# A change to a kernel

A Trainium2 kernel in Tile. Each change is traced through the code before it is run; then its result is given, and at the end why.

## The inputs

From the reference program:

~~~python
D_MODEL = 1024
BATCH = 1
SEQ = 256
DEPTH = 4
N_MIXERS = 4
N_HEADS = 8
HEAD_DIM = D_MODEL // N_HEADS
D_FF = 4 * D_MODEL
ROPE_THETA = 10000.0
NORM_EPS = 1e-6
NEG_INF = -1e30
NSA_KV_GROUPS = 2
NSA_HEADS_PER_GROUP = N_HEADS // NSA_KV_GROUPS
NSA_CMP_BLOCK = 32
NSA_CMP_STRIDE = 16
NSA_SEL_BLOCK = 64
NSA_SEL_TOPK = 16
NSA_WINDOW = 512
NSA_QBLOCK = 64
NSA_FORCE_BONUS = 1000.0
NSA_IN_DIM = N_HEADS * HEAD_DIM + 6 * NSA_KV_GROUPS * HEAD_DIM + 3 * N_HEADS
SB_QBLOCK = 128
CONV_WIDTH = 31
MOBA_BLOCK = 256
MOBA_TOPK = 3
MOBA_QBLOCK = 32
N_NSA = (DEPTH + 3) // 4
N_SB = (DEPTH + 2) // 4
N_CONV = (DEPTH + 1) // 4
N_MOBA = DEPTH // 4
kernel_name = 'hybrid_nsa_stickbreak_conformer_moba_trunk'
_drawn_inputs = setup_inputs
def setup_inputs(seed: int = 0) -> dict:
    key = jax.random.key(seed)
    keys = iter(jax.random.split(key, 32))
    def w(shape, fan_in):
        return jax.random.normal(next(keys), shape, jnp.float32) * (fan_in ** -0.5)
    def gain(shape):
        return 1.0 + 0.05 * jax.random.normal(next(keys), shape, jnp.float32)
    def small(shape, s):
        return s * jax.random.normal(next(keys), shape, jnp.float32)
    D, DH, L = D_MODEL, HEAD_DIM, NSA_CMP_BLOCK
    return {
        'x': jax.random.normal(next(keys), (BATCH, SEQ, D), jnp.float32),
        'attn_norm': gain((DEPTH, D)),
        'mlp_norm': gain((DEPTH, D)),
        'mlp_w_up': w((DEPTH, D, D_FF), D),
        'mlp_w_down': w((DEPTH, D_FF, D), D_FF),
        'nsa_w_in': w((N_NSA, D, NSA_IN_DIM), D),
        'nsa_q_norm': gain((N_NSA, DH)),
        'nsa_k_norm': gain((N_NSA, 3, DH)),
        'nsa_cmp_pos': small((N_NSA, 2, L, DH), 0.1),
        'nsa_w_cmp': w((N_NSA, 2, L, DH, DH), L * DH),
        'nsa_w_out': w((N_NSA, N_HEADS * DH, D), N_HEADS * DH),
        'sb_w_in': w((N_SB, D, 3 * N_HEADS * DH), D),
        'sb_w_out': w((N_SB, N_HEADS * DH, D), N_HEADS * DH),
        'conv_w_in': w((N_CONV, D, 2 * D), D),
        'conv_dw_w': w((N_CONV, CONV_WIDTH, D), CONV_WIDTH),
        'conv_dw_b': small((N_CONV, D), 0.02),
        'conv_ln_g': gain((N_CONV, D)),
        'conv_ln_b': small((N_CONV, D), 0.02),
        'conv_w_out': w((N_CONV, D, D), D),
        'moba_w_in': w((N_MOBA, D, 3 * N_HEADS * DH), D),
        'moba_q_norm': gain((N_MOBA, DH)),
        'moba_k_norm': gain((N_MOBA, DH)),
        'moba_w_out': w((N_MOBA, N_HEADS * DH, D), N_HEADS * DH),
    }
def setup_inputs(seed=0):
    import zlib
    import numpy as np
    out = dict(_drawn_inputs(seed))
    spreads = {}
    factors = {'nsa_q_norm': 3.948,
     'nsa_k_norm': 4.259,
     'conv_dw_b': 4.145,
     'conv_ln_g': 3.298,
     'conv_ln_b': 8.0,
     'moba_q_norm': 8.0,
     'moba_k_norm': 8.0}
    for name, (base, spread) in spreads.items():
        noise = np.random.default_rng([zlib.crc32(name.encode()), seed]).standard_normal(out[name].shape)
        drawn = base * np.exp(spread * noise) if base else spread * noise
        out[name] = __import__('jax').numpy.asarray(drawn.astype(out[name].dtype))
    for name, factor in factors.items():
        out[name] = (out[name] * factor).astype(out[name].dtype)
    return out
~~~

## The kernel

This version passes the check below. Parts that the changes do not touch are left out, as marked.

~~~python
import math
from contextlib import ExitStack
import numpy as np
import concourse.bass as bass
import concourse.tile as tile
from concourse import mybir
from concourse._compat import with_exitstack
F32 = mybir.dt.float32
F32R = mybir.dt.float32r
AF = mybir.ActivationFunctionType
ALU = mybir.AluOpType
AX = mybir.AxisListType
P = 128
S = 256
D = 1024
NT = S // P
KT = D // P
DFF = 4096
NH = 8
DH = 128
EPS = 1e-6
SCALE = DH ** -0.5
NEG = -1e30
CW = 31
NEG_SUM = -1e20
HU = 144
CONV_PLAN = (
# ... lines 28 to 30 left out
    (("stack", 3),),
    (("stack", 4), ("fetch", 0)),
    (("stack", 5), ("fetch", 1), ("pe", 0), ("taps", 4)),
    (("stack", 6), ("fetch", 2), ("pe", 1), ("taps", 5), ("pe", 2), ("taps", 6), ("split", 0)),
    (("stack", 7), ("fetch", 3), ("rows", 0), ("rows", 1), ("pe", 3), ("taps", 7), ("pe", 4), ("rows", 2), ("rows", 3),
     ("pe", 5), ("split", 1), ("pe", 6), ("rows", 4), ("rows", 5), ("pe", 7), ("rows", 6), ("rows", 7)),
)
FILL = 11
EARLY = 2
LATE = 8
STEPS = ((0, 1), (1, 1), (2, 2), (4, 2), (6, 2))
TURNS = (6,)
UNITS = ((4, 0), (4, 1)) + tuple((h, t) for t in range(2) for h in range(5, 8))
M1 = 3
LAG = 1
UPF = 2
FIRST = 4
NSA_CHUNKS = (
# ... lines 49 to 55 left out
NSA_BASE = {"q": 0, "kc": 1024, "vc": 1280, "ks": 1536, "vs": 1792, "kw": 2048, "vw": 2304, "gates": 2560}
# ... lines 57 to 59 left out
def trunk(ctx: ExitStack, tc: tile.TileContext, A: dict, out: bass.AP):
    nc = tc.nc
    const = ctx.enter_context(tc.tile_pool(name="const", bufs=1))
    rawp = ctx.enter_context(tc.tile_pool(name="rawp", bufs=3))
    hlp = ctx.enter_context(tc.tile_pool(name="hlp", bufs=8))
    act = ctx.enter_context(tc.tile_pool(name="act", bufs=2))
    sm = ctx.enter_context(tc.tile_pool(name="sm", bufs=4))
    ps = ctx.enter_context(tc.tile_pool(name="ps", bufs=2, space=bass.MemoryType.PSUM))
    def bank(tag, name):
        return ps.tile([P, 512], F32, tag=tag, bufs=4 if tag == "B" else 2, name=name)
    def start_norm(i):
        n = Norm()
        n.g = gains[:, i]
        n.xT = act.tile([P, KT, 2, NT, P], F32R, tag="aT", name="xT")
        n.s2 = act.tile([P, S], F32, tag="s2", name="s2")
        return n
    def split(hi, lo, src):
        a = nc.scalar.copy(hi, src)
        return a, nc.vector.tensor_sub(lo, src, hi.bitcast(F32))
    def prep(n, m):
        gain_split(n, m)
        squares(n, m)
    def gain_split(n, m):
        hi = n.xT[:, m, 0].rearrange("p t c -> p (t c)")
        lo = n.xT[:, m, 1].rearrange("p t c -> p (t c)")
        nc.scalar.mul(hi, xr[:, m], n.g[:, m:m + 1])
        nc.vector.scalar_tensor_tensor(lo, xr[:, m], n.g[:, m:m + 1], hi.bitcast(F32), op0=ALU.mult, op1=ALU.subtract)
    def squares(n, m):
        if m == 0:
            nc.scalar.activation(n.s2, xr[:, m], AF.Square)
        else:
            sq = act.tile([P, S], F32, tag="sq", name="sq")
            nc.scalar.activation(sq, xr[:, m], AF.Square)
            nc.vector.tensor_add(n.s2, n.s2, sq)
    def token_stats(n, tag):
        o = bank(tag, "ms")
        for t in range(NT):
            nc.tensor.matmul(o[:, 2 * t:2 * t + 2], lhsT=n.s2[:, t * P:(t + 1) * P], rhs=mean[:, 0:2], start=t == 0,
                             stop=t == NT - 1, skip_group_check=True)
        n.me = sm.tile([P, NT], F32, tag="nme", name="nme")
        nc.vector.tensor_scalar(n.me, o[:, 0:2 * NT].rearrange("p (t c) -> p t c", c=2)[:, :, 0], EPS, None,
                                op0=ALU.add)
    def finish(m, o, n):
        nc.vector.tensor_add(xr[:, m], xr[:, m], o)
        prep(n, m)
    def rstd(n):
        r = sm.tile([P, NT], F32, tag="rstd", name="rstd")
        nc.gpsimd.tensor_tensor(r, n.me, nhalf[:, :NT], op=ALU.pow)
        return [r[:, t:t + 1] for t in range(NT)]
    def broadcast_rows(dst, cols, tag):
        o = bank(tag, "bc")
        for t in range(NT):
            nc.tensor.matmul(o[:, t * P:(t + 1) * P], lhsT=cols[t].to_broadcast([P, P]), rhs=ident, start=t == 0,
                             stop=t == NT - 1, skip_group_check=True)
        if dst is None:
            return o
        nc.scalar.copy(dst, o[:, :S])
    def piece(src, n, parts, before=None, raw=None):
        w = n // parts
        loaded = raw is not None
        if not loaded:
            raw = rawp.tile([P, 2048], F32, tag="raw", name="raw")
        if before is None and not loaded:
            nc.sync.dma_start(raw[:, :n], src)
        got = []
        for i in range(parts):
            wh = hlp.tile([P, 1024], F32R, tag="wh", name="wh")
            wl = hlp.tile([P, 1024], F32R, tag="wl", name="wl")
            r = raw[:, i * w:(i + 1) * w]
            if before is None:
                nc.scalar.copy(wh[:, :w], r)
                nc.vector.tensor_sub(wl[:, :w], r, wh[:, :w].bitcast(F32))
            else:
                for k in range(2):
                    h = slice(k * w // 2, (k + 1) * w // 2)
                    go = before()
                    nc.sync.dma_start(r[:, h], src[:, i * w + h.start:i * w + h.stop])
                    go()
                    nc.scalar.copy(wh[:, h], r[:, h])
                    nc.vector.tensor_sub(wl[:, h], r[:, h], wh[:, h].bitcast(F32))
            got.append((wh, wl))
        return got
    def col_chunk(w, off, width, before=None, halves=(0, 1), raw=None):
        views = []
        for half in halves:
            n = 4 * width
            for wh, wl in piece(w[:, off + half * n:off + (half + 1) * n], n, 2, before, None if half else raw):
                for k in range(2):
                    views.append((wh[:, k * width:(k + 1) * width], wl[:, k * width:(k + 1) * width]))
        return views
    waiting = []
    def flush():
        while waiting:
            waiting.pop(0)()
    def mm3(o, aT, kt, t, w, first, last):
        wh, wl = w
        nc.tensor.matmul(o, lhsT=aT[:, kt, 0, t, :], rhs=wh, start=first, stop=False)
        nc.tensor.matmul(o, lhsT=aT[:, kt, 0, t, :], rhs=wl, start=False, stop=False)
        nc.tensor.matmul(o, lhsT=aT[:, kt, 1, t, :], rhs=wh, start=False, stop=last)
    def proj(aT, views, width, tags):
        os_ = [bank(tag, "proj") for tag in tags]
        for kt in range(KT):
            if kt in TURNS and waiting:
                waiting.pop(0)()
            for t in range(NT):
                mm3(os_[t][:, :width], aT, kt, t, views[kt], kt == 0, kt == KT - 1)
        return os_
    def proj_T(aT, v, fs):
        os_ = [bank("B", "projT") for f in fs]
        for kt in range(KT):
            for part, width in enumerate((2 * S, S)):
                rhs = aT[:, kt] if part == 0 else aT[:, kt, 0]
                for o, f in zip(os_, fs):
                    nc.tensor.matmul(o[:, :width], lhsT=v[kt][part][:, f * P:(f + 1) * P], rhs=rhs,
                                     start=kt == 0 and part == 0, stop=kt == KT - 1 and part == 1)
        return os_
    def mm3_T(o, w, aT, kt, first, last):
        wh, wl = w
        nc.tensor.matmul(o, lhsT=wh, rhs=aT[:, kt, 0], start=first, stop=False, skip_group_check=True)
        nc.tensor.matmul(o, lhsT=wh, rhs=aT[:, kt, 1], start=False, stop=False, skip_group_check=True)
        nc.tensor.matmul(o, lhsT=wl, rhs=aT[:, kt, 0], start=False, stop=last, skip_group_check=True)
    class Acc:
        def __init__(self):
            self.b = {}
        def add(self, m, w, aT, kt, first, last):
            if m // 2 not in self.b:
                self.b[m // 2] = bank("AC"[m // 4], f"acc{m // 2}")
            fs = slice(m * P, (m + 1) * P)
            mm3_T(self.tile(m), (w[0][:, fs], w[1][:, fs]), aT, kt, first and m % 2 == 0, last)
        def tile(self, m):
            return self.b[m // 2][:, (m % 2) * S:(m % 2 + 1) * S]
    class Out:
        def __init__(self, aT, w, n, early=4):
            self.aT, self.n = aT, n
            self.w, self.src, self.raws = [], w, {}
            self.acc = Acc()
            if early:
                self.load(range(early))
        def load(self, parts):
            for i in parts:
                self.w += piece(self.src[:, i * 2048:(i + 1) * 2048], 2048, 2, raw=self.raws.get(i))
        def fetch(self, i, eng):
            self.raws[i] = rawp.tile([P, 2048], F32, tag="raw", name="raw")
            eng.dma_start(self.raws[i], self.src[:, i * 2048:(i + 1) * 2048])
        def go(self, kts, ms):
            last = KT - 1 in kts
            pairs = [(m, kt) for m in ms for kt in kts] if last else [(m, kt) for kt in kts for m in ms]
            for m, kt in pairs:
                self.acc.add(m, self.w[kt], self.aT, kt, kt == 0, kt == KT - 1)
                if kt == KT - 1:
                    finish(m, self.acc.tile(m), self.n)
    def mlp(i, n, nxt_i, side=None, raw=None):
        with tc.tile_pool(name=f"mlp{i}", bufs=2) as mp:
# ... lines 213 to 217 left out
            rinv = sm.tile([P, NT], F32, tag="rinv", name="rinv")
            if final:
                xs = [mp.tile([P, D], F32, tag=f"xs{t}", bufs=1, name=f"xs{t}") for t in range(NT)]
            def stats():
                token_stats(n, "B")
                nc.vector.reciprocal(rinv, n.me)
                if final:
                    for t in range(NT):
                        for c in range(2):
                            pt = bank("B", "xt")
                            for k in range(4):
                                nc.tensor.transpose(pt[:, k * P:(k + 1) * P], xr[:, 4 * c + k, t * P:(t + 1) * P],
                                                    ident)
                            nc.scalar.copy(xs[t][:, c * 512:(c + 1) * 512], pt)
            def add(t, h):
                y = mp.tile([P, 512], F32, tag="y", name="y")
                moved = nc.scalar.mul(y, rows[t, h], rinv[:, t:t + 1])
                def go():
                    pt = bank("A", "yT")
                    for k in range(4):
                        nc.tensor.transpose(pt[:, k * P:(k + 1) * P], y[:, k * P:(k + 1) * P], ident)
                    x = xr[:, 4 * h:4 * h + 4, t * P:(t + 1) * P]
                    nc.vector.tensor_add(x, x, pt.rearrange("p (a b) -> p a b", b=P))
                    if t == NT - 1:
                        for k in range(4):
                            gain_split(nxt, 4 * h + k)
                waiting.append(go)
                return moved
            def up(j):
                v = col_chunk(A[f"up{i}"], j * 4096, 512, raw=None if j else raw)
                s = mp.tile([P, 4, S], F32, tag="s", name="s")
                os_ = []
                for f in range(4):
# ... lines 251 to 253 left out
                    b = mp.tile([P, S], F32, tag="b", name="b")
                    nc.scalar.copy(b, o[:, S:])
                    nc.vector.tensor_add(s[:, f], o[:, :S], b)
                q = mp.tile([P, 4, S], F32, tag="q", name="q")
                nc.vector.scalar_tensor_tensor(q, s, 0.0, s, op0=ALU.max, op1=ALU.mult)
                u = mp.tile([P, 4, 2, NT, P], F32R, tag="u", name="u")
# ... lines 260 to 300 left out
    def gain_tables(eng, G, tabs, gains, gsw, n):
        st = rawp.tile([P, 2048], F32, tag="raw", name="tabs")
        g = st[:, :2 * n * DH].rearrange("p (i n d) -> p i n d", i=2, n=n)
        for i, a in enumerate((gains, gsw)):
            nc.sync.dma_start(g[:, i], bass.AP(tensor=a.tensor, offset=a.offset, ap=[[0, P], [DH, n], [1, DH]]))
        cs = st[:, 1024:].rearrange("p (t q i d) -> p t q i d", t=NT, q=2, i=2)
        nc.sync.dma_start(cs, tabs)
        for t in range(NT):
            for i in range(2):
                eng.tensor_tensor(G[:, t, i, 0], g[:, i, 0], cs[:, t, 0, i], op=ALU.mult)
                eng.tensor_tensor(G[:, t, i, 1:], g[:, i, 1:],
                                        cs[:, t, 1, i][:, None, :].to_broadcast([P, n - 1, DH]), op=ALU.mult)
    def swapped(a, nh):
        return bass.AP(tensor=a.tensor, offset=a.offset + 64, ap=[a.ap[0], [DH, nh], [-64, 2], [1, 64]])
    def head_sum(pool, v, nh, me, ss):
        sq = pool.tile([P, 4, DH], F32, tag="t2", bufs=3, name="sq")
        nc.scalar.activation(sq[:, :nh], v, AF.Square)
        nc.vector.tensor_reduce(ss, sq[:, :nh], axis=AX.X, op=ALU.add)
        nc.vector.tensor_scalar(ss, ss, me, None, op0=ALU.add)
    def head_scale(pool, v, nh, me, dst):
        ss = sm.tile([P, 4], F32, tag="ss", name="ss")
        head_sum(pool, v, nh, me, ss[:, :nh])
        nc.gpsimd.tensor_tensor(dst, ss[:, :nh], nhalf[:, :nh], op=ALU.pow)
    def head_scales(pool, os_, nh, he, joint=True):
        ss = sm.tile([P, NT, 4], F32, tag="ss2", name="ss2")
        got = []
        for t in range(NT):
            head_sum(pool, os_[t][:, :nh * DH].rearrange("p (h d) -> p h d", d=DH), nh, he[t], ss[:, t, :nh])
            if not joint:
                r = sm.tile([P, 4], F32, tag="rs", name="rs")
                nc.gpsimd.tensor_tensor(r[:, :nh], ss[:, t, :nh], nhalf[:, :nh], op=ALU.pow)
                got.append(r)
        if joint:
            rs = sm.tile([P, NT, 4], F32, tag="rs8", name="rs8")
# ... lines 335 to 338 left out
    def rope(pool, src, nh, g1, g2, shape4=None):
        m1 = pool.tile([P, 4, DH], F32, tag="m1", bufs=M1, name="m1")
        m2 = pool.tile([P, 4, DH], F32, tag="t2", bufs=3, name="m2")
# ... lines 342 to 355 left out
    def normed(pool, src, nh, rs):
        v = src.rearrange("p (h d) -> p h d", d=DH)
        qn = pool.tile([P, 4 * DH], F32, tag="t2", bufs=3, name="qn")
        nc.vector.tensor_tensor(qn[:, :nh * DH].rearrange("p (h d) -> p h d", d=DH), v,
                                rs[:, :nh, None].to_broadcast([P, nh, DH]), op=ALU.mult)
        return qn[:, :nh * DH]
    def head_eps(n):
        got = []
        for t in range(NT):
            e = sm.tile([P, 1], F32, tag="heps", name="heps")
            nc.vector.tensor_scalar(e, n.me[:, t:t + 1], DH * EPS, None, op0=ALU.mult)
            got.append(e)
        return got
    def nsa(n, first):
        aT = n.xT
        nxt = start_norm(4)
        with tc.tile_pool(name="nsa", bufs=1) as sp:
            G = sp.tile([P, NT, 2, 4, DH], F32, name="G")
            mks = sp.tile([P, 256], F32, name="mks")
            mk = sp.tile([P, 256], F32R, name="mk")
            diag2 = mk[:, None, :P].to_broadcast([P, 2, P])
            posT = sp.tile([P, 2, 32], F32, name="posT")
            qT = sp.tile([P, NH, S], F32, name="qT")
            kcat = sp.tile([P, 2, 544], F32, name="kcat")
            vv = sp.tile([P, NT, 2, 2, DH], F32, name="vv")
            gates = sp.tile([P, NT, NH, 3], F32, name="gates")
            rq = sp.tile([P, NT, NH], F32, name="rq")
            nrq = sp.tile([P, NT, NH], F32, name="nrq")
            vcmp = sp.tile([P, DH], F32, name="vcmp")
            wcmp = [sp.tile([P, P], F32, name=f"wcmp{i}") for i in range(3)]
            quarters = sp.tile([P, 32], F32, name="quarters")
            oT = act.tile([P, KT, 2, NT, P], F32R, tag="aT", name="oT")
            with tc.tile_pool(name="nsw", bufs=2) as wp:
                he, rx, nrx = [], [], []
                def stats():
                    token_stats(n, "B")
                    he.extend(head_eps(n))
                    rx.extend(rstd(n))
                    for t in range(NT):
                        r_ = sm.tile([P, 1], F32, tag="nrx", name="nrx")
                        nc.vector.tensor_scalar(r_, rx[t], -1.0, None, op0=ALU.mult)
                        nrx.append(r_)
                def transpose_to(dsts, srcs):
                    def go():
                        pt = bank("B", "pt")
                        for i, s_ in enumerate(srcs):
                            nc.tensor.transpose(pt[:, i * P:(i + 1) * P], s_, ident)
                        for d_, (a, b) in dsts:
                            v = pt[:, a * P:b * P].rearrange("p (a b) -> p a b", b=P)
                            if len(d_.shape) == 4:
                                v = v.rearrange("p a (n r) -> p a n r", r=16)
                            nc.scalar.copy(d_, v)
                    waiting.append(go)
                def queries(t, src, h0, nh):
                    v = src.rearrange("p (h d) -> p h d", d=DH)
                    head_scale(wp, v, nh, he[t], rq[:, t, h0:h0 + nh])
                    r = rope(wp, src, nh, G[:, t, 0, 0:1].to_broadcast([P, nh, DH]),
                             G[:, t, 1, 0:1].to_broadcast([P, nh, DH]))
                    nc.vector.tensor_scalar(nrq[:, t, h0:h0 + nh], rq[:, t, h0:h0 + nh], -1.0, None, op0=ALU.mult)
                    transpose_to([(qT[:, h0:h0 + nh, t * P:(t + 1) * P], (0, nh))], [r[:, h] for h in range(nh)])
                kcT = wp.tile([P, 2, 16, 36], F32, tag="kcT", bufs=1, name="kcT")
# ... lines 417 to 420 left out
                def chunk(ci):
                    width = (offs[ci + 1] - offs[ci]) // 8
                    if ci == 0:
                        views = col_chunk(A["nsa_w"], 0, width, first)
                        for m in range(KT):
                            squares(n, m)
                        ahead.extend(col_chunk(A["nsa_w"], offs[1], width, None, (0,)))
                        gain_tables(nc.vector, G, A["rope"], A["nsa_gain"], A["nsa_gsw"], 4)
                    elif ci == 1:
                        views = ahead + col_chunk(A["nsa_w"], offs[1], width, None, (1,))
                    else:
                        views = col_chunk(A["nsa_w"], offs[ci], width)
                    os_ = proj(aT, views, width, "AC")
                    for t in range(NT):
                        o = os_[t]
                        ts_ = slice(t * P, (t + 1) * P)
                        if not he:
                            stats()
                        if t == 0 and ci < 2:
                            rs = head_scales(wp, os_, 2 + 2 * ci, he)
                        if ci == 0:
                            kn = normed(wp, o[:, :256], 2, rs[t])
                            r = rope(wp, kn, 2, G[:, t, 0, 1:2].to_broadcast([P, 2, DH]),
                                     G[:, t, 1, 1:2].to_broadcast([P, 2, DH]))
                            vc = wp.tile([P, 2, DH], F32, tag="vc", name="vc")
                            nc.scalar.mul(vc, o[:, 256:].rearrange("p (a b) -> p a b", b=P), rx[t])
                            cols = [kcT[:, kv, :, 1 + 16 * t:17 + 16 * t].rearrange("p r (n g) -> p g n r", g=2)
                                    for kv in range(2)]
                            transpose_to([(cols[0], (0, 2)), (cols[1], (2, 4))],
                                         [r[:, 0], r[:, 1], vc[:, 0], vc[:, 1]])
                        elif ci == 1:
                            kn = normed(wp, o, 4, rs[t])
                            g1, g2 = ([G[:, t, i, 2 + k:3 + k].to_broadcast([P, 2, DH]) for k in range(2)]
                                      for i in range(2))
                            r = rope(wp, kn, 4, g1, g2, True)
                            base = 288 * t
                            transpose_to([(kcat[:, :, base:base + P], (0, 2)),
                                          (kcat[:, :, base + P:base + 2 * P], (2, 4))], [r[:, h] for h in range(4)])
                        elif ci == 2:
                            queries(t, o, 0, 4)
                        elif ci == 5:
                            queries(t, o[:, :384], 5, 3)
                        else:
                            g = ci - 3
                            nc.scalar.mul(vv[:, t, :, g], o[:, :256].rearrange("p (a b) -> p a b", b=P), rx[t])
                            if ci == 3:
                                gt = gates[:, t].rearrange("p a b -> p (a b)")
                                nc.scalar.activation(gt, o[:, 256:280], AF.Exp, scale=nrx[t])
                                nc.vector.tensor_scalar(gt, gt, 1.0, None, op0=ALU.add)
                            else:
                                queries(t, o[:, 256:384], 4, 1)
                def tables():
                    nc.sync.dma_start(mks, A["nsa_mask"])
                    nc.vector.tensor_copy(mk, mks)
                    nc.gpsimd.tensor_copy(identr, ident)
                    nc.sync.dma_start(posT, A["nsa_pos"])
                    nc.sync.dma_start(quarters, A["cmp_sum"])
                    nc.gpsimd.memset(kcT[:, :, :, 34:36], 0.0)
                    for z in [vcmp] + wcmp:
                        nc.gpsimd.memset(z, 0.0)
                    nc.gpsimd.tensor_copy(kcT[:, :, :, 0:34:33], posT.rearrange("p k (a r) -> p k r a", a=2))
                def compress(kv):
                    pc = bank("B", "pc")
                    for hf in range(2):
                        raw = rawp.tile([P, 2048], F32, tag="raw", name="rawc")
                        nc.sync.dma_start(raw, A["nsa_cmp"][:, kv, hf * 2048:(hf + 1) * 2048])
                        for k in range(16):
                            r, a = divmod(k, 2)
                            j = 64 * a + 32 * (r % 2)
                            nc.tensor.matmul(pc[j:j + 32, :DH], lhsT=kcT[:, kv, 8 * hf + r, 3 * a:3 * a + 32],
                                             rhs=raw[:, k * DH:(k + 1) * DH], start=hf == 0 and r < 2,
                                             stop=hf == 1 and r >= 6, skip_group_check=True)
                    part = wp.tile([P, DH], F32, tag="part", name="part")
                    nc.scalar.copy(part, pc[:, :DH])
                    pt = bank("B", "pt")
                    if kv == 0:
                        nc.tensor.matmul(pt[:, :32], lhsT=part, rhs=quarters, start=True, stop=True)
                        for g in range(2):
                            nc.scalar.copy(kcat[:, g, 256:288], pt[:, :32])
                    else:
                        nc.tensor.matmul(pt[:32, :DH], lhsT=quarters, rhs=part, start=True, stop=True)
                        nc.scalar.copy(vcmp[:32], pt[:32, :DH])
                def scores(h, t):
# ... lines 504 to 507 left out
                    mx = sm.tile([P, 3], F32, tag="mx", name="mx")
                    if t == 0:
                        s0 = bank("B", "sc")
                        nc.tensor.matmul(s0[:, 256:288], lhsT=identr, rhs=mk[:, P + 32 * g:][:, :32],
                                         start=True, stop=False, skip_group_check=True)
                        nc.tensor.matmul(s0[:, :256], lhsT=identr, rhs=diag2, start=False, stop=False,
                                         skip_group_check=True)
                        nc.tensor.matmul(s0[:, :288], lhsT=q, rhs=kcat[:, g, :288], start=False, stop=True,
                                         skip_group_check=True)
                        nc.vector.tensor_reduce(mx[:, 0:2], s0[:, :256].rearrange("p (a b) -> p a b", b=P),
                                                axis=AX.X, op=ALU.max)
                        views = [s0[:, :P], s0[:, P:256], s0[:, 256:288]]
                    else:
                        kb = kcat[:, g]
                        views = []
                        for br in range(2):
                            s0 = bank("B", f"sc{br}")
                            nc.tensor.matmul(s0[:, P:256], lhsT=identr, rhs=mk[:, :P], start=True, stop=False,
                                             skip_group_check=True)
                            if br == 0:
                                nc.tensor.matmul(s0[:, 256:288], lhsT=identr, rhs=mk[:, P + 64 + 32 * g:][:, :32],
                                                 start=False, stop=False, skip_group_check=True)
                                nc.tensor.matmul(s0[:, 256:288], lhsT=q, rhs=kb[:, 256:288], start=False, stop=False,
                                                 skip_group_check=True)
                                cmp_view = s0[:, 256:288]
                            rhs = bass.AP(tensor=kb.tensor, offset=kb.offset + br * P,
                                          ap=[kb.ap[0], [288, 2], [1, P]])
                            nc.tensor.matmul(s0[:, :256], lhsT=q, rhs=rhs, start=False, stop=True,
                                             skip_group_check=True)
                            nc.vector.tensor_reduce(mx[:, br:br + 1], s0[:, :256], axis=AX.X, op=ALU.max)
                            views.append(s0[:, :256])
                        views.append(cmp_view)
                    nc.vector.tensor_reduce(mx[:, 2:3], views[2], axis=AX.X, op=ALU.max)
                    nm = sm.tile([P, 3], F32, tag="nm", name="nm")
                    nc.vector.tensor_scalar(nm, mx, NEG_SUM, nr, op0=ALU.max, op1=ALU.mult)
                    pr = wp.tile([P, 544], F32, tag="pr", bufs=4, name="pr")
                    sums = sm.tile([P, 3], F32, tag="sums", name="sums")
# ... lines 545 to 547 left out
                    co = sm.tile([P, 3], F32, tag="co", name="co")
# ... lines 549 to 555 left out
                def mix(h, t, pr):
                    g = h // 4
                    nb = 1 + t
                    w = nb * P
                    pp = bank("C", "pp")
                    for i in range(2 * nb):
                        nc.tensor.transpose(pp[:, i * P:(i + 1) * P], pr[:, i * P:(i + 1) * P], ident)
                    PT = wp.tile([P, 4, P], F32, tag="PT", bufs=3, name="PT")
                    nc.scalar.copy(PT[:, :2 * nb], pp[:, :2 * w].rearrange("p (a b) -> p a b", b=P))
                    po = bank("C", "po")
                    nc.tensor.transpose(po[:32, :P], pr[:, 2 * w:2 * w + 32], ident)
                    PTc = wcmp[0]
                    wcmp.append(wcmp.pop(0))
                    nc.scalar.copy(PTc[:32], po[:32, :P])
                    ov = po[:, P:256]
                    for k in range(2 * nb):
                        nc.tensor.matmul(ov, lhsT=vv[:, k % nb, k // nb, g], rhs=PT[:, k], start=k == 0, stop=False)
                    nc.tensor.matmul(ov, lhsT=vcmp, rhs=PTc, start=False, stop=True)
                    split(oT[:, h, 0, t], oT[:, h, 1, t], ov)
                def attend(units, first=None):
                    held = []
                    for i, (h, t) in enumerate(units):
                        if first and i in first:
                            first[i]()
                        held.append((h, t, scores(h, t)))
                        if i >= LAG:
                            mix(*held.pop(0))
                    for u in held:
                        mix(*u)
                chunk(0)
                tables()
                chunk(1)
                chunk(2)
                compress(0)
                chunk(3)
                flush()
                attend([(h, t) for t in range(NT) for h in range(4)], {1: lambda: compress(1)})
                chunk(4)
                chunk(5)
                attend(UNITS, {1: lambda: waiting.pop(0)(), 2: flush})
                o = Out(oT, A["nsa_wo"], nxt)
                o.go(range(4), range(4))
                o.go(range(4, 8), range(4))
                o.go(range(4), range(4, 8))
                o.go(range(4, 8), range(4, 8))
        return nxt
    def stick(n):
        aT = n.xT
        nxt = start_norm(5)
        with tc.tile_pool(name="sb", bufs=1) as sp, tc.tile_pool(name="sbw", bufs=2) as wp:
            mkr = sp.tile([P, P], F32R, name="mkr")
            tri = sp.tile([P, 2, P], F32R, name="tri")
            st = wp.tile([P, 384], F32, tag="e", bufs=3, name="st")
            nc.sync.dma_start(st, A["sb_tri"])
            nc.vector.tensor_copy(mkr, st[:, :P])
            nc.vector.tensor_copy(tri, st[:, P:].rearrange("p (a b) -> p a b", b=P))
            qT = sp.tile([P, NH, S], F32, name="qT")
            kT = sp.tile([P, NH, S], F32, name="kT")
            vv = sp.tile([P, NT, D], F32, name="vv")
            rbc = sp.tile([P, S], F32, name="rbc")
            rx = []
            def stats():
                token_stats(n, "C")
                rx.extend(rstd(n))
                broadcast_rows(rbc, rx, "C")
            oT = act.tile([P, KT, 2, NT, P], F32R, tag="aT", name="oT")
            def heads_T(col, dst, h0, scale):
# ... lines 623 to 625 left out
                for f in range(4):
# ... lines 627 to 631 left out
                    b = wp.tile([P, S], F32, tag="b", name="b")
                    nc.scalar.copy(b, o[:, S:])
                    nc.vector.tensor_add(b, o[:, :S], b)
                    nc.vector.scalar_tensor_tensor(dst[:, h0 + f], b, scale, rbc, op0=ALU.mult, op1=ALU.mult)
            def values(col, hf):
                v = col_chunk(A["sb_w"], col * 4096, 512)
                os_ = proj(aT, v, 512, "AC")
                for t in range(NT):
                    nc.scalar.mul(vv[:, t, hf * 512:(hf + 1) * 512], os_[t], rx[t])
            def logits(h):
                z = bank("B", "z")[:, :384]
                nc.tensor.matmul(z[:, :S], lhsT=identr, rhs=mkr[:, None, :].to_broadcast([P, 2, P]), start=True,
                                 stop=False, skip_group_check=True)
                nc.tensor.matmul(z[:, P:], lhsT=kT[:, h, :P], rhs=qT[:, h], start=False, stop=False,
                                 skip_group_check=True)
                nc.tensor.matmul(z[:, :P], lhsT=kT[:, h, P:], rhs=qT[:, h, P:], start=False, stop=True,
                                 skip_group_check=True)
                e = wp.tile([P, 384], F32, tag="e", bufs=3, name="e")
                nc.scalar.activation(e, z, AF.Abs)
                nc.scalar.activation(e, e, AF.Exp, scale=-1.0)
                nc.scalar.activation(e, e, AF.Ln, bias=1.0)
                s_ = wp.tile([P, 384], F32, tag="sp", bufs=2, name="sp_")
                nc.vector.scalar_tensor_tensor(s_, z, 0.0, e, op0=ALU.max, op1=ALU.add)
                parts = wp.tile([P, 2, 384], F32R, tag="parts", bufs=4, name="parts")
# ... lines 656 to 658 left out
            def weights(z, parts):
                for i in range(2):
                    nc.tensor.matmul(z, lhsT=tri[:, 0], rhs=parts[:, i], start=False, stop=False,
                                     skip_group_check=True)
                    nc.tensor.matmul(z[:, S:], lhsT=tri[:, 1], rhs=parts[:, i, :P], start=False, stop=i == 1,
                                     skip_group_check=True)
                a = wp.tile([P, 384], F32, tag="a", bufs=4, name="a")
                nc.scalar.activation(a, z, AF.Exp)
                return a
            def mix(h, a):
                ov = bank("B", "ov")
                hs = slice(h * DH, (h + 1) * DH)
                nc.tensor.matmul(ov[:, :S], lhsT=vv[:, 0, hs], rhs=a[:, P:], start=True, stop=False)
                nc.tensor.matmul(ov[:, P:S], lhsT=vv[:, 1, hs], rhs=a[:, :P], start=False, stop=True)
                split(oT[:, h, 0], oT[:, h, 1], ov[:, :S].rearrange("p (t c) -> p t c", c=P))
# ... lines 674 to 691 left out
    def taps_tile(ch):
        w = tapp.tile([P, 8, 4, 32], F32, tag="taps", bufs=4, name="taps")
        nc.vector.tensor_tensor(w.rearrange("p g m (e q) -> p (g m e) q", q=16),
                                eye[:, None, :].to_broadcast([P, 64, 16]),
                                tp[:, ch, :, None].to_broadcast([P, 64, 16]), op=ALU.mult)
        taps[ch] = w
    def conv(n):
        aT = n.xT
        nxt = start_norm(6)
        with tc.tile_pool(name="cv", bufs=1) as sp, tc.tile_pool(name="cvw", bufs=2) as wp, \
                tc.tile_pool(name="cvd", bufs=2, space=bass.MemoryType.DRAM) as dp:
            cw = sp.tile([P, KT, 4], F32, name="cw")
            nc.sync.dma_start(cw, A["conv_small"])
            up = sp.tile([P, KT, 2, HU], F32, name="upad")
            nc.vector.memset(up[:, :, :, :15], 0.0)
            nc.vector.memset(up[:, :, :, 15 + P:], 0.0)
            us = sp.tile([P, KT, S], F32, name="us")
            st6 = sp.tile([P, KT, 6], F32, name="st6")
            mv = sp.tile([P, NT, 2], F32, name="mv")
            rbc = sp.tile([P, S], F32, name="rbc")
            oT = act.tile([P, KT, 2, NT, P], F32R, tag="aT", name="oT")
            ust, uc = {}, {}
            def stack(ch):
                dr = dp.tile([2, P, HU], F32, tag="dr", name="dr")
                last[:1] = [nc.scalar.dma_start(dr.rearrange("e p y -> p e y"), up[:, ch])]
                n = 8 * HU - 4
                st = wp.tile([P, 8 * HU], F32, tag="st", bufs=5, name="st")
                for e in range(2):
                    last[3] = nc.gpsimd.dma_start(st[64 * e:64 * e + 64, :n],
                                                  bass.AP(tensor=dr.tensor, offset=dr.offset + e * P * HU,
                                                          ap=[[8 * HU, 16], [1, 4], [1, n]]))
                ust[ch] = st
            def on_pe(ch):
                st = ust.pop(ch)
                o = bank("B", "cv")
                for h in range(2):
                    for m in range(4):
                        for c in range(4):
                            x = (4 * h + c) * HU + 4 * m
                            nc.tensor.matmul(o[32 * c:32 * c + 32, h * P:(h + 1) * P], lhsT=taps[ch][:, 4 * h + c, m],
                                             rhs=st[:, x:x + P], start=m == 0, stop=m == 3, skip_group_check=True)
                uc[ch] = wp.tile([P, 2, P], F32, tag="uc", bufs=3, name="uc")
                last[2] = nc.vector.tensor_tensor(uc[ch], o[:, :S].rearrange("p (h j) -> p h j", h=2),
                                        cw[:, ch, 0:2, None].to_broadcast([P, 2, P]), op=ALU.add)
            def by_token(ch):
                u = uc.pop(ch)
                pt = bank("AC"[ch % 2], "uT")
                for h in range(2):
                    nc.tensor.transpose(pt[:, h * P:(h + 1) * P], u[:, h], ident)
                nc.vector.bn_stats(st6[:, ch], pt[:, :S].rearrange("p (g e q) -> p g q e", e=2, q=16))
                nc.scalar.copy(us[:, ch], pt[:, :S])
# ... lines 743 to 745 left out
            def split_out(i):
                with tc.issue_after(last[1].ins), tc.issue_after(last[2].ins):
                    outs[0].load([i])
            def fetch(i):
                k = 0 if i < 3 else 3
                with tc.issue_after(last[k].ins):
                    outs[0].fetch(i, nc.gpsimd if k else nc.scalar)
            def run(work):
                for kind, what in work:
                    {"stack": stack, "pe": on_pe, "rows": by_token, "fetch": fetch, "split": split_out,
                 "taps": taps_tile}[kind](what)
            def gate(ch, o):
                ab = wp.tile([P, 2, S], F32, tag="ab", name="ab")
                nc.vector.tensor_tensor(ab, o.rearrange("p (a b) -> p a b", a=2),
                                        rbc[:, None, :].to_broadcast([P, 2, S]), op=ALU.mult)
                last[1] = nc.scalar.activation(ab[:, 1], ab[:, 1], AF.Sigmoid)
                a, b = (ab[:, i].rearrange("p (j e) -> p e j", e=2) for i in range(2))
                last[2] = nc.vector.tensor_mul(up[:, ch, :, 15:15 + P], a, b)
                run(CONV_PLAN[ch])
# ... lines 765 to 770 left out
                def products(f, kts):
                    for i in range(2):
                        fs = slice((2 * i + f) * P, (2 * i + f + 1) * P)
                        for kt in kts:
                            for m, (wi, xi) in enumerate(((0, 0), (0, 1), (1, 0))):
                                nc.tensor.matmul(os_[f][:, i * S:(i + 1) * S], lhsT=v[kt][wi][:, fs],
                                                 rhs=aT[:, kt, xi], start=kt == 0 and m == 0 and i == 0,
                                                 stop=kt == KT - 1 and m == 2, skip_group_check=True)
# ... lines 779 to 795 left out
            rs = sm.tile([P, NT], F32, tag="rstd", name="rs")
# ... lines 797 to 801 left out
            for c0, w in STEPS:
                h = slice(c0, c0 + w)
                un = wp.tile([P, 2, NT, P], F32, tag="ab", name="un")
# ... lines 805 to 809 left out
                ac = wp.tile([P, 2, S], F32, tag="ac", name="ac")
# ... lines 811 to 823 left out
            raw = rawp.tile([P, 2048], F32, tag="raw", name="raw")
# ... lines 825 to 829 left out
    def moba(n):
        aT = n.xT
        nxt = start_norm(7)
        with tc.tile_pool(name="mb", bufs=1) as sp:
            G = sp.tile([P, NT, 2, 2, DH], F32, name="G")
            qT = sp.tile([P, NH, S], F32, name="qT")
            kT = sp.tile([P, NH, S], F32, name="kT")
            vv = sp.tile([P, NT, D], F32, name="vv")
            mkr = sp.tile([P, P], F32R, name="mkr")
            rq = sp.tile([P, NT, NH], F32, name="rq")
            oT = act.tile([P, KT, 2, NT, P], F32R, tag="aT", name="oT")
            with tc.tile_pool(name="mbw", bufs=2) as wp:
                st = wp.tile([P, 384], F32, tag="p2", bufs=4, name="st")
                he, rx = [], []
                def stats():
                    token_stats(n, "B")
                    he.extend(head_eps(n))
                    rx.extend(rstd(n))
                def heads(col, dst, h0, ty):
# ... lines 849 to 854 left out
                    for t in range(NT):
# ... lines 856 to 867 left out
                        def go(r=r, t=t):
                            pt = bank("B", "pt")
                            for h in range(4):
                                nc.tensor.transpose(pt[:, h * P:(h + 1) * P], r[:, h], ident)
                            nc.scalar.copy(dst[:, h0:h0 + 4, t * P:(t + 1) * P], pt.rearrange("p (a b) -> p a b", b=P))
                        waiting.append(go)
                def values(col, hf):
                    v = col_chunk(A["moba_w"], col * 4096, 512)
                    os_ = proj(aT, v, 512, "AC")
                    for t in range(NT):
                        nc.scalar.mul(vv[:, t, hf * 512:(hf + 1) * 512], os_[t], rx[t])
                def weights(h):
                    sc = bank("B", "sc")
                    nc.tensor.matmul(sc[:, P:384], lhsT=identr, rhs=mkr[:, None, :].to_broadcast([P, 2, P]), start=True,
                                     stop=False, skip_group_check=True)
                    nc.tensor.matmul(sc[:, :S], lhsT=qT[:, h, P:], rhs=kT[:, h], start=False, stop=False,
                                     skip_group_check=True)
                    nc.tensor.matmul(sc[:, S:384], lhsT=qT[:, h, :P], rhs=kT[:, h, :P], start=False, stop=True,
                                     skip_group_check=True)
                    nm = sm.tile([P, 2], F32, tag="nm", name="nm")
                    parts = ((1, slice(0, S)), (0, slice(S, 384)))
                    for t, sl in parts:
                        nc.vector.tensor_reduce(nm[:, t:t + 1], sc[:, sl], axis=AX.X, op=ALU.max)
                    nc.vector.scalar_tensor_tensor(nm, nm, -1.0, rq[:, :, h], op0=ALU.mult, op1=ALU.mult)
                    p = wp.tile([P, 384], F32, tag="p2", bufs=4, name="p")
                    sums = sm.tile([P, 2], F32, tag="sums", name="sums")
# ... lines 894 to 900 left out
                def turned(p):
                    pp = bank("B", "pp")
                    for i, c in enumerate((S, 0, P)):
                        nc.tensor.transpose(pp[:, i * P:(i + 1) * P], p[:, c:c + P], ident)
                    pT = wp.tile([P, 384], F32, tag="pT", bufs=4, name="pT")
                    nc.scalar.copy(pT, pp[:, :384])
                    return pT
                def mix(h, pT):
                    ov = bank("B", "ov")
                    hs = slice(h * DH, (h + 1) * DH)
                    nc.tensor.matmul(ov[:, :S], lhsT=vv[:, 0, hs], rhs=pT[:, :S], start=True, stop=False)
                    nc.tensor.matmul(ov[:, P:S], lhsT=vv[:, 1, hs], rhs=pT[:, S:], start=False, stop=True)
                    split(oT[:, h, 0], oT[:, h, 1], ov[:, :S].rearrange("p (t c) -> p t c", c=P))
                heads(0, kT, 0, 1)
                heads(1, qT, 0, 0)
                values(2, 0)
                flush()
                p = [weights(h) for h in range(4)]
                heads(3, kT, 4, 1)
                pT = [turned(x) for x in p]
                heads(4, qT, 4, 0)
                for h in range(4):
                    mix(h, pT[h])
                flush()
                p = [weights(h) for h in range(4, 8)]
                values(5, 1)
                o = Out(oT, A["moba_wo"], nxt)
                pT = []
                for kt in range(4):
                    o.go([kt], range(8))
                    pT.append(turned(p[kt]))
                for h in range(4):
                    mix(4 + h, pT[h])
                o.go(range(4, 8), range(8))
        return nxt
    xr = const.tile([P, KT, S], F32, name="xr")
    gains = const.tile([P, 8, KT], F32, name="gains")
    ident = const.tile([P, P], F32, name="ident")
    nc.scalar.dma_start(gains, A["norms"])
    nc.scalar.dma_start(ident, A["ident"])
    nhalf = const.tile([P, 4], F32, name="nhalf")
    nc.vector.memset(nhalf, -0.5)
    mean = const.tile([P, P], F32, name="mean")
    nc.vector.memset(mean, 1.0 / D)
    n = start_norm(0)
    feats = list(range(KT))
    def load_x():
        m = feats.pop(0)
        if m < 2 or m % 2 == 0:
            ms = slice(m, m + (1 if m < 2 else 2))
            nc.sync.dma_start(xr[:, ms], A["x"][:, ms])
        return lambda: gain_split(n, m)
    o = bank("C", "warm")
    for _ in range(10):
        nc.tensor.matmul(o[:, :P], lhsT=mean, rhs=mean, start=True, stop=True)
    identr = const.tile([P, P], F32R, name="identr")
    n = nsa(n, load_x)
    n = mlp(0, n, 1)
    n = stick(n)
    taps = {}
    with tc.tile_pool(name="taps", bufs=1) as tapp:
        tp = tapp.tile([P, KT, 64], F32, name="tp")
        nc.sync.dma_start(tp, A["conv_taps"])
        eye = tapp.tile([P, 16], F32, name="eye")
        nc.sync.dma_start(eye, A["eye16"])
        n = mlp(1, n, 2, lambda j: taps_tile(j) if j < 4 else None)
        n, raw = conv(n)
    n = mlp(2, n, 3, None, raw)
    n = moba(n)
    mlp(3, n, None)
def _chunks(w, cols):
    out = []
    for c in cols:
        a = np.concatenate([w[:, i:j] for i, j in c], axis=1)
        out.append(a.reshape(KT, P, -1).transpose(1, 0, 2).reshape(P, -1))
    return np.ascontiguousarray(np.concatenate(out, axis=1))
def _even(n, width=512):
    return [[(i, i + width)] for i in range(0, n, width)]
def _constants():
# ... lines 980 to 1005 left out
    return {
        "cmp_sum": quarters.reshape(P, 32),
        "ident": np.eye(P, dtype=np.float32), "rope": rope, "causal": causal,
        "nsa_mask": np.ascontiguousarray(mask.astype(np.float32)), "sb_tri": tri.astype(np.float32),
    }
def _layout(x):
# ... lines 1012 to 1026 left out
    a["nsa_wo"] = _chunks(f["nsa_w_out"][0], _even(D, D))
    swap = lambda g: np.concatenate([g[:, 64:], g[:, :64]], axis=1)
    g = np.concatenate([f["nsa_q_norm"], f["nsa_k_norm"][0]], axis=0)
    a["nsa_gain"], a["nsa_gsw"] = g, swap(g)
    g = np.concatenate([f["moba_q_norm"], f["moba_k_norm"]], axis=0)
    a["moba_gain"], a["moba_gsw"] = g, swap(g)
    a["nsa_pos"] = np.ascontiguousarray(f["nsa_cmp_pos"][0].transpose(2, 0, 1))
    a["nsa_cmp"] = np.ascontiguousarray(
        f["nsa_w_cmp"][0].reshape(2, 2, 16, DH, DH).transpose(3, 0, 2, 1, 4).reshape(P, 2, -1))
    thirds = [[(b + 512 * h, b + 512 * h + 512)] for h in range(2) for b in (0, 1024, 2048)]
# ... lines 1037 to 1051 left out
    a["eye16"] = np.tile(np.repeat(np.eye(16, dtype=np.float32), 4, axis=0), (2, 1))
# ... lines 1053 to 1056 left out
def kernel(**inputs):
# ... lines 1058 to 1061 left out
    aps = {k[3:]: nc.dram_tensor(k, v.shape, mybir.dt.from_np(v.dtype), kind="ExternalInput").ap()
           for k, v in arrays.items()}
    out = nc.dram_tensor("out", (S, D), F32, kind="ExternalOutput").ap()
# ... lines 1065 to 1071 left out
~~~

## The check

Each version is built for the chip and then run in the instruction-level simulator with its race detector on. The run must end, and the outputs must be finite and agree with the reference within bounds. A version can fail by a data race, a semaphore race, a deadlock, NaN or inf, wrong values, a read of memory that it has not written, or a refusal by the build. The simulator fills memory that was never written with NaN and refuses most reads of bytes that still belong to an earlier tile. Tile gives a tile its slot at its first write; tiles of one tag take their slots in the order in which the code first writes them, while other ready work may be reordered; a deadlock over slots is found when the kernel is built. The race detector takes semaphore waits and drains, with what follows from them, as order. Queue order serves between TensorE's matmuls and transposes, except in the row-tile case below; on another engine it does not order a compute instruction's write after an earlier compute instruction's read, whatever the distance. It also counts as data races, when nothing orders them, two engines on one PSUM bank and 32-partition quadrant, reads included; two matmuls from different row tiles of one tiling mode into one bank and quadrant; and two Pool instructions in which different Q7 cores both read or both write the same 16 partitions, the cores being counted from each operand's start partition. A wait on an engine's compute instruction covers its earlier compute instructions. Most reads of SBUF or PSUM bytes last written under another tensor's name are refused, padding included.

## Change 1, to the kernel above

~~~diff
--- before.py
+++ after.py
@@ -39,7 +39,7 @@
 EARLY = 2
 LATE = 8
 STEPS = ((0, 1), (1, 1), (2, 2), (4, 2), (6, 2))
-TURNS = (6,)
+TURNS = (3, 6)
 UNITS = ((4, 0), (4, 1)) + tuple((h, t) for t in range(2) for h in range(5, 8))
 M1 = 3
 LAG = 1
@@ -479,17 +479,21 @@
                     for z in [vcmp] + wcmp:
                         nc.gpsimd.memset(z, 0.0)
                     nc.gpsimd.tensor_copy(kcT[:, :, :, 0:34:33], posT.rearrange("p k (a r) -> p k r a", a=2))
+                held = nxt.xT.rearrange("p k s t c -> p (k s t c)").bitcast(F32)
+                def fetch(kv):
+                    for hf in range(2):
+                        h = slice(hf * 2048, (hf + 1) * 2048)
+                        nc.sync.dma_start(held[:, h], A["nsa_cmp"][:, kv, h])
                 def compress(kv):
                     pc = bank("B", "pc")
                     for hf in range(2):
-                        raw = rawp.tile([P, 2048], F32, tag="raw", name="rawc")
-                        nc.sync.dma_start(raw, A["nsa_cmp"][:, kv, hf * 2048:(hf + 1) * 2048])
                         for k in range(16):
                             r, a = divmod(k, 2)
                             j = 64 * a + 32 * (r % 2)
                             nc.tensor.matmul(pc[j:j + 32, :DH], lhsT=kcT[:, kv, 8 * hf + r, 3 * a:3 * a + 32],
-                                             rhs=raw[:, k * DH:(k + 1) * DH], start=hf == 0 and r < 2,
-                                             stop=hf == 1 and r >= 6, skip_group_check=True)
+                                             rhs=held[:, (16 * hf + k) * DH:(16 * hf + k + 1) * DH],
+                                             start=hf == 0 and r < 2, stop=hf == 1 and r >= 6,
+                                             skip_group_check=True)
                     part = wp.tile([P, DH], F32, tag="part", name="part")
                     nc.scalar.copy(part, pc[:, :DH])
                     pt = bank("B", "pt")
@@ -585,11 +589,14 @@
                 chunk(0)
                 tables()
                 chunk(1)
+                fetch(0)
+                compress(0)
                 chunk(2)
-                compress(0)
+                fetch(1)
+                compress(1)
                 chunk(3)
                 flush()
-                attend([(h, t) for t in range(NT) for h in range(4)], {1: lambda: compress(1)})
+                attend([(h, t) for t in range(NT) for h in range(4)])
                 chunk(4)
                 chunk(5)
                 attend(UNITS, {1: lambda: waiting.pop(0)(), 2: flush})
~~~

### Trace

1. The diff, hunk by hunk.
   - `TURNS = (3, 6)`: `proj` may pop `waiting` at kt 3 and at kt 6, where it popped only at kt 6. This touches every caller of `proj`.
   - `held`: a flat F32 view of `nxt.xT` (pool `act`, tag "aT", [128, 8, 2, 2, 128] F32R).
   - `fetch(kv)`: two DMAs of 2048 columns each into `held`.
   - `compress`: the "raw" tile and its DMAs go, and `rhs` comes from `held`.
   - Call order: `fetch(0)`, `compress(0)` after `chunk(1)`; `fetch(1)`, `compress(1)` after `chunk(2)`; the hook `{1: lambda: compress(1)}` of the first `attend` goes.

2. TURNS and the closures. Does `compress(0)`, now one chunk earlier, still see the whole of `kcT`?
   - `chunk(0)` starts with `waiting` empty and appends two closures, t=0 (columns 1:17) and t=1 (columns 17:33).
   - `chunk(1)` pops the first at kt 3 and the second at kt 6, before its own two are appended.
   - `tables()` writes columns 0 and 33 through `0:34:33`, and 34:36 by memset. The reads `3 * a:3 * a + 32` span 0:32 and 3:35.
   - Every column therefore has a writer ahead of its read. With the old single turn the t=1 closure would have been missing, so the TURNS edit is what makes the move possible.

3. Later pops.
   - `chunk(2)` pops the two closures of `chunk(1)`, and `chunk(3)` pops the two of `chunk(2)`, which completes `kcat` and heads 0 to 3 of `qT`. The `flush()` finds nothing.
   - `chunk(4)` appends two (head 4); `chunk(5)` pops both and appends two.
   - In `attend(UNITS, ...)`, the hook at unit 1 calls `waiting.pop(0)()` on a list of two, so no IndexError arises. The hook at unit 2 flushes the last one. Units 0 and 1 use head 4, already written; heads 5 to 7 begin at unit 2, after the flush.

4. Shape and dtype of `held`.
   - 8 * 2 * 2 * 128 = 4096 F32 columns. `fetch` fills 0:2048 and 2048:4096.
   - `compress` reads `(16 * hf + k) * DH`: hf=0, k=0 gives 0:128; hf=0, k=15 gives 1920:2048; hf=1, k=15 gives 3968:4096. All are in range and match the old layout of `raw`.
   - Both matmul operands are F32, as before. The DMA to SBUF from the sync queue is without a cast.
   - Inside `attend`, `held = []` is a local of that function, so it does not disturb the name that `fetch` and `compress` close over.

5. Order between `compress(0)` reads and `fetch(1)` writes. Both use the one tile `nxt.xT`, so Tile records the write after read and generates the wait. `finish` later overwrites the same tile through `gain_split`, with the same tracking. No untracked access appears here.

6. Slots of tag "aT". `act` is opened with `bufs=2`, and no "aT" tile overrides that. Three tiles of this tag are live in `nsa`: `n.xT`, `nxt.xT` and `oT`. Who takes which slot?
   - `n.xT` is first written by `gain_split` in `chunk(0)`: slot 0. It is read by every `proj(aT, ...)` up to `chunk(5)`.
   - Before the change, `oT` was first written by `split(oT[:, h, 0, t], ...)` in the first `attend`: slot 1. `nxt.xT` was first written by `finish` under `Out.go`, after `chunk(5)`, and could take slot 0.
   - After the change, `fetch(0)` is the first write of `nxt.xT`, and it comes before any `mix`. `nxt.xT` takes slot 1.
   - `nxt.xT` is also the result of `nsa`, filled by `finish` and read by the following `mlp`. `finish` adds products that read `oT`, so slot 1 cannot come free before `oT` has been written.
   - `oT` must therefore wait for slot 0, that is, for the last read of `n.xT` in `chunk(5)`.

7. Can `chunk(4)` and `chunk(5)` run ahead of the first `attend`'s blocked writes? The scheduler may reorder ready work, so the PSUM banks have to be followed.
   - `chunk(4)` calls `proj(aT, views, width, "AC")`, which takes one bank of tag "A" and one of tag "C". Tag "C" has 2 slots (`bufs=4 if tag == "B" else 2`).
   - Each `mix` in the first `attend` takes two "C" banks, `pp` and then `po`. Eight units make 16 "C" tiles, all first written before the "C" tile of `chunk(4)`, since tiles of one tag are first written in code order.
   - Unit 0: `pp` is freed by the copy to `PT`. `po` holds `ov = po[:, P:256]`, which only `split(oT..., ov)` reads, so it stays until `oT` has a slot.
   - Unit 1: `pp` uses the other "C" slot and frees it; `po` takes it and then stays for the same reason.
   - Unit 2: `pp` finds both "C" slots held by `po` of units 0 and 1. Units 3 to 7 queue behind it.
   - The t=1 projection of `chunk(4)` queues behind all of them, and `chunk(5)` behind that.

8. The cycle, closed: the first `split` needs a slot for `oT`; that slot needs `n.xT` released; the release needs the t=1 matmuls of `chunk(4)` and `chunk(5)`; those need a "C" bank; the "C" banks need the `split` of units 0 and 1. No reordering inside the tag order breaks it. The other route, releasing `nxt.xT`, needs `oT` written and read first, which is the same dependency.

9. The remaining places. Dropping the "raw" tiles of `compress` lowers pressure on `rawp`. `compress(1)` writes `vcmp[:32]` after the memsets of `tables()`, and its new place ahead of `attend` is earlier than any `mix` that reads `vcmp`. `pc` and `pt` come from tag "B" with 4 slots and are released by ScalarE copies. The extra turn reaches `moba` too, whose `heads` is partly left out; the two closures per `heads` call still sit in the list until a pop or a `flush()`. Lines 504 to 507 of `scores` are left out and cannot free an "aT" slot held by `n.xT`.

10. Weighing. The data values and the ordering of the moved compression hold up. The fault is the early first write of `nxt.xT`, which takes the slot that `oT` used, with only two slots in "aT" and the two "C" banks tying `chunk(4)` to the blocked `mix`. It holds on every schedule that keeps the tag order, and a slot cycle of this kind is met when the kernel is built, before any value is computed. The forecast is a deadlock.

Verdict before the run: it deadlocks (chance of passing: 4 in 100).

### Result

The version deadlocked.

~~~text
DeadlockException: Deadlock detected!
Tile oT_117 (needed by I-755, InstTensorCopy from kernel.py::77) is waiting for a slot of tag 'aT' of pool 'act' (bufs=2); all of that tag's slots are held by xT_83, xT_97.
Tile pp_808 (needed by I-809, InstMatmult from kernel.py::566) is waiting for a slot of tag 'C' of pool 'ps' (bufs=2); all of that tag's slots are held by po_749, po_781.
Tile wh_1498 (needed by I-1500, InstTensorCopy from kernel.py::130) is waiting for a slot of tag 'wh' (without tag= or offset=, a tile's tag is its name) of pool 'hlp' (bufs=8); all of that tag's slots are held by wh_1000, wh_1004, wh_1010, wh_1014, wh_1096, wh_1100, wh_1106, wh_1110.
Tile pr_913 (needed by I-915, InstActivation from kernel.py::550) is waiting for a slot of tag 'pr' (without tag= or offset=, a tile's tag is its name) of pool 'nsw' (bufs=4); all of that tag's slots are held by pr_766, pr_798, pr_835, pr_872.
Tile raw_1526 (needed by I-1527, InstDMACopy from kernel.py::123) is waiting for a slot of tag 'raw' (without tag= or offset=, a tile's tag is its name) of pool 'rawp' (bufs=3); all of that tag's slots are held by raw_1496, raw_1506, raw_1516.
Tile pt_1134 (needed by I-1135, InstMatmult from kernel.py::402) is waiting for a slot of tag 'B' of pool 'ps' (bufs=4); all of that tag's slots are held by sc0_900, sc0_941, sc1_906, sc1_947.
If the tiles on a line above must be live at the same time, raise bufs= for their tag or give some of them another tag.
  line 1074, in kernel: with tile.TileContext(nc) as tc:
~~~

## Trying a fix

Steps 6 to 8 found it: xT_83 and xT_97 hold both 'aT' slots against oT_117, and po_749 and po_781 hold 'C' against pp_808. `held = nxt.xT...` set it off. The weights need a tile that ends with `compress(1)`; one in 'aT' adds no space.

~~~diff
--- before.py
+++ after.py
@@ -480,5 +480,5 @@
                         nc.gpsimd.memset(z, 0.0)
                     nc.gpsimd.tensor_copy(kcT[:, :, :, 0:34:33], posT.rearrange("p k (a r) -> p k r a", a=2))
-                held = nxt.xT.rearrange("p k s t c -> p (k s t c)").bitcast(F32)
+                held = act.tile([P, 4096], F32, tag="aT", name="held")
                 def fetch(kv):
                     for hf in range(2):
~~~

The order of first writes in 'aT' becomes `n.xT`, `held`, `oT`, `nxt.xT`. `held` ends with the reads of `compress(1)`, ahead of the first `mix`, so `oT` gets its slot while `n.xT` is live; `nxt.xT` follows after `chunk(5)`. The new tile takes 4096 * 4 bytes per partition, exactly the slot's size. The remaining risk is a fault of the earlier compression or the extra turn in left-out lines, which the build had hidden; it looks small. Chance of passing: 90 in 100.

The patched version passed the check.

The pass confirms the slot order: with `held` as its own "aT" tile, the build and the simulated run go through. It does not prove the extra turn alone, and the patched version was not run on a chip. The patch cures the fault and keeps `fetch` and `compress` where the change put them. It gives up the reuse of `nxt.xT`: `oT` now waits for `compress(1)` to release a slot.

## Why change 1 failed

The rule is Tile's slot allocation, shown by the message: a tile takes its slot at its first write, and a tag has only `bufs` slots. Before the change, the late first write of `nxt.xT`, by `finish` under `Out` after `chunk(5)`, protected these lines. `n.xT` had then had its last use, so the two slots served three tiles.

On a chip. The build stops while the instructions are being ordered, so no program exists and nothing reaches a chip.

The trace in hindsight. Steps 6 to 8 decided it: the third "aT" tile, then the two `po` banks that keep `chunk(4)` from releasing `n.xT`. The deadlock message and the pass of the patched version bear them out. 

The closure counts of steps 2 and 3 also hold on recount. The failing version stopped at the build and never ran the moved compression; the patched version ran it together with `TURNS = (3, 6)` and passed, though neither was tested alone. Step 9 notes the left-out lines of `scores` and `heads`; the finding does not rest on them.

To carry over. When a change borrows a not-yet-written tile as scratch, list every tile of its tag with first write and last read against `bufs`. If the early write takes the slot another tile needs, follow what that tile's writers hold, such as PSUM banks, to see whether the slot's release depends on them.
